# A change to a kernel

A Trainium2 kernel in raw Bass. Each change is traced through the code before it is run; then its result is given, and at the end why.

## The inputs

From the reference program:

~~~python
D_MODEL = 1024
BATCH = 1
SEQ = 256
DEPTH = 2
D_MIX = D_MODEL
S5_WIDTH = D_MIX // 2
S5_GROUP_CH = 16
S5_GROUPS = S5_WIDTH // S5_GROUP_CH
S5_STATE = 64
S5_CHUNK = 128
GLA_WIDTH = D_MIX - S5_WIDTH
GLA_HEADS = 4
GLA_DK = GLA_WIDTH // 2
GLA_HEAD_K = GLA_DK // GLA_HEADS
GLA_HEAD_V = GLA_WIDTH // GLA_HEADS
GLA_GATE_RANK = 16
GLA_GATE_TAU = 16.0
GLA_CHUNK = 64
IN_SPLITS = (S5_WIDTH, S5_WIDTH + GLA_DK, S5_WIDTH + 2 * GLA_DK, S5_WIDTH + 2 * GLA_DK + GLA_WIDTH, S5_WIDTH + 2 * GLA_DK + 2 * GLA_WIDTH)
IN_COLS = S5_WIDTH + 2 * GLA_DK + 2 * GLA_WIDTH + GLA_GATE_RANK
D_FF = 7 * D_MODEL // 2
N_EXPERTS = 8
TOP_K = 2
N_DENSE = (DEPTH + 1) // 2
N_MOE = DEPTH // 2
DN_ALPHA = (2.0 * DEPTH) ** 0.25
DN_BETA = (8.0 * DEPTH) ** -0.25
N_MOD = 6
MOD_STD = 0.1
LN_EPS = 1e-5
RMS_EPS = 1e-6
CHUNK = 64
Q_BLOCK = 128
N_MEM = 256
EPS = 1e-6
DA_HEADS = 4
DA_DIM = 64
DA_VDIM = 2 * DA_DIM
SB_HEADS = 4
SB_DIM = 64
MLA_HEADS = 4
MLA_NOPE = 64
MLA_ROPE = 32
MLA_V = 64
def setup_inputs(seed=0):
    out = dict(first_inputs(seed))
    for name, value in second_inputs(seed + 1).items():
        if name != "x":
            out[name + "_2"] = value
    return out
def setup_inputs(seed=0):
    import zlib
    import numpy as np
    out = dict(_drawn_inputs(seed))
    spreads = {}
    factors = {'mod_b': 2.893,
     's5_lam_re': 64.0,
     's5_lam_im': 40.216,
     's5_log_dt': 4.942,
     's5_b_re': 25.698,
     's5_b_im': 45.076,
     's5_c_re': 8.0,
     's5_c_im': 20.488,
     's5_b_glu': 8.0,
     'gla_b_alpha': 8.0,
     'gla_head_gain': 4.893,
     'moe_b_router': 3.514,
     'mix_norm_g_2': 3.693,
     'da_q_norm_g_2': 8.0,
     'da_k_norm_g_2': 8.0,
     'da_lambda_2': 2.681,
     'da_subln_g_2': 8.0,
     'sb_out_g_2': 8.0,
     'mla_cq_norm_g_2': 8.0,
     'mla_ckv_norm_g_2': 6.389,
     'mla_q_norm_g_2': 8.0,
     'mla_k_norm_g_2': 8.0,
     'mla_out_g_2': 8.0,
     'memx_norm_g_2': 8.0,
     'mem_norm_g_2': 8.0,
     'mem_q_norm_g_2': 8.0,
     'mem_k_norm_g_2': 8.0,
     'ffn_norm_g_2': 3.627}
    for name, (base, spread) in spreads.items():
        noise = np.random.default_rng([zlib.crc32(name.encode()), seed]).standard_normal(out[name].shape)
        drawn = base * np.exp(spread * noise) if base else spread * noise
        out[name] = jnp.asarray(drawn.astype(out[name].dtype))
    for name, factor in factors.items():
        out[name] = (out[name] * factor).astype(out[name].dtype)
    return out
~~~

## The kernel

This version passes the check below. Parts that the changes do not touch are left out, as marked.

~~~python
import math
import numpy as np
import concourse.bass as bass
from concourse import mybir
from contextlib import ExitStack
F32 = mybir.dt.float32
F32R = mybir.dt.float32r
ALU = mybir.AluOpType
ACT = mybir.ActivationFunctionType
AX = mybir.AxisListType
ADD, SUB, MUL, MAX, MIN = ALU.add, ALU.subtract, ALU.mult, ALU.max, ALU.min
D, F, L = 1024, 3584, 2
NE = 8
ALPHA = (2.0 * L) ** 0.25
INC1, INC2 = 2064, 2720
NLEV = 6
RING, SLOT = 5, 2048
NCV, CV = 4, 1024
AR_N = 14848
MAGIC = 12582912.0
C1 = 6.28125
C2 = 2.0 * math.pi - 6.28125
PI_IN = 3.1415925
NEG = -1.0e30
K_ID, K_J, K_MASK = 0, 128, 256
K_IOTA = K_MASK + 7 * 128
K_OH = K_IOTA + 256
K_ROPE = K_OH + 384
K_GM = K_ROPE + 64
K_SB = K_GM + 2
K_ONE = K_SB + 128
K_UP = K_ONE + 128
K_N = K_UP + 128
def t5_buckets(rel):
    nb, exact = 16, 8
    n = np.abs(rel)
    big = exact + (np.log(np.maximum(n, 1).astype(np.float32) / np.float32(exact))
                   / np.float32(math.log(128 / exact)) * np.float32(nb - exact)).astype(np.int32)
    return (rel > 0).astype(np.int32) * nb + np.where(n < exact, n, np.minimum(big, nb - 1))
# ... lines 40 to 64 left out
    def __init__(self, eng, sem, step):
        self.eng, self.sem, self.step, self.val = eng, sem, step, 0
        self.cost, self.kind = (2.9 if step == 16 else 0.2), None
def flat(ws):
    for w in ws:
        if w is None:
            continue
        if isinstance(w, Node):
            yield w
        else:
            yield from flat(w)
class Queues:
    ENG = ("pe", "v", "a", "g", "sp")
    def __init__(self, nc, ctx, name="s_"):
        self.nc, self.ctx, self.name = nc, ctx, name
        self.sem = {e: ctx.enter_context(nc.semaphore(name + e)) for e in self.ENG}
        self.q = {e: [] for e in self.ENG}
        self.last = {e: None for e in self.ENG}
        self.held = {e: [] for e in self.ENG}
        self.nsem = 0
        self.parent = None
    def strand(self):
        s = Queues.__new__(Queues)
        s.nc, s.ctx, s.name, s.sem, s.parent = self.nc, self.ctx, self.name, self.sem, self
        s.q = {e: [] for e in self.ENG}
        s.last = dict(self.last)
        s.held = {e: list(self.held[e]) for e in self.ENG}
        return s
# ... lines 93 to 96 left out
        kind = None
# ... lines 98 to 128 left out
    def new_sem(self):
        if self.parent is not None:
            return self.parent.new_sem()
        self.nsem += 1
        return self.ctx.enter_context(self.nc.semaphore(f"{self.name}d{self.nsem}"))
    def op(self, e, fn, *ws):
        n = Node(e, self.sem[e], 1)
        waits = list(flat(ws)) + self.held[e]
        self.held[e] = []
        if e != "pe" and self.last[e] is not None:
            waits.append(self.last[e])
        self.last[e] = n
        self.q[e].append((fn, waits, n))
        return n
    def place(self, e, *ws):
        n = Node(e, self.sem[e], 1)
        self.q[e].append([None, list(flat(ws)), n])
        self.last[e] = n
        n.entry = self.q[e][-1]
        return n
    @staticmethod
    def fill(n, fn, *ws):
        n.entry[0] = fn
        n.entry[1].extend(flat(ws))
    def dma(self, e, sem, dst, src, *ws, **kw):
        n = Node(e, sem, 16)
        waits = list(flat(ws))
        if e != "sp":
            waits += self.held[e]
            self.held[e] = []
        self.q[e].append((lambda eng: eng.dma_start(dst, src, **kw), waits, n))
        return n
    def fence(self):
        ends = [self.last[e] for e in ("pe", "v", "a", "g") if self.last[e] is not None]
        for e in ("pe", "v", "a", "g"):
            self.held[e] = self.held[e] + ends
        return ends
    def optional(self, sub, flag, flag_node):
        ends = [self.last[e] for e in ("pe", "v", "a", "g") if self.last[e] is not None]
        for e in self.ENG:
            self.q[e].append(((sub, flag, flag_node), ends + [flag_node], Node(e, self.sem[e], 0)))
    def number(self):
        wanted = {id(w) for e in self.ENG for _, ws, _ in self.q[e] for w in ws}
        wanted |= {id(w) for w in self.last.values()}
        total = {}
        for e in self.ENG:
            for fn, _, n in self.q[e]:
                if fn is None:
                    n.val = total.get(id(n.sem), 0)
                elif n.step == 16 or id(n) in wanted:
                    total[id(n.sem)] = total.get(id(n.sem), 0) + n.step
                    n.val = total[id(n.sem)]
    def run(self, e, eng, known=None):
# ... lines 182 to 211 left out
        def _(eng):
            run("pe", eng)
        @block.vector
        def _(eng):
            run("v", eng)
        @block.scalar
        def _(eng):
            run("a", eng)
        @block.gpsimd
        def _(eng):
            run("g", eng)
        @block.sync
        def _(eng):
            run("sp", eng)
def build(nc, w, taps=(), stop=None):
    ctx = ExitStack()
    with ctx:
        main = Queues(nc, ctx)
        over = Queues(nc, ctx, "o_")
        class Q:
            now = main
            new_sem = staticmethod(lambda: Q.now.new_sem())
            op = staticmethod(lambda *a: Q.now.op(*a))
            dma = staticmethod(lambda *a, **k: Q.now.dma(*a, **k))
            fence = staticmethod(lambda: Q.now.fence())
        def sb(name, n):
            return ctx.enter_context(nc.sbuf_tensor(name, [128, n], F32))
        KC = sb("KC", K_N)
        X = sb("X", 2048)[:, :].rearrange("p (t n) -> p t n", t=2)
        H = sb("H", 2048)[:, :].rearrange("p (t n) -> p t n", t=2)
        def sbr(name, n):
            return ctx.enter_context(nc.sbuf_tensor(name, [128, n], F32R))[:, :]
        with nc.sbuf_tensor("HF", [128, 4096], F32) as HF:
            pass
        HTR = sbr("HTR", 4096).rearrange("p (z n) -> p z n", z=2)
        WH, WL = sbr("WH", NCV * CV), sbr("WL", NCV * CV)
        MOD = sb("MOD", 6144)
        ROWS = sb("ROWS", 4608)
        RG = sb("RG", RING * SLOT)
        PC = sb("PC", 128)[:, :].rearrange("p (n c) -> p n c", n=4)
        ST = sb("ST", 512)
        CB = sb("CB", 512)
        BLK = sb("BLK", 256)
        with nc.sbuf_tensor("AR", [128, AR_N], F32) as AR:
            pass
        ATR = sbr("ATR", 2048)
        sb("AR_rest", AR_N - 2048 - 2560)
        DER = sbr("DER", 2048)
        PTR = sbr("PTR", 512)
        PS = ctx.enter_context(nc.psum_tensor("PS", [128, 8, 512], F32))
        scratch = nc.dram_tensor("bias_scratch", (8, 384), F32, kind="Internal").ap()
        HT8 = tuple(HTR[:, z, :].rearrange("p (k n) -> p k n", k=8) for z in range(2))
        IDN = KC[:, K_ID:K_ID + 128]
        JM = KC[:, K_J:K_J + 128]
        def size(o):
            n = 1
            for d in o.shape[1:]:
                n *= d
            return n
        def took(n, cost, kind=None):
            n.cost, n.kind = cost, kind
            return n
        def V(fn, *ws):
            return Q.op("v", fn, *ws)
        def A(fn, *ws):
            return Q.op("a", fn, *ws)
        def G(fn, *ws):
            return Q.op("g", fn, *ws)
        def tt(o, a, b, op, *ws, eng="v"):
            return took(Q.op(eng, lambda e: e.tensor_tensor(o, a, b, op), *ws), 0.07 + size(o) / 960)
        def ts(o, a, s1, s2, op0, op1=None, *ws, eng="v"):
            if s2 is None:
                return took(Q.op(eng, lambda e: e.tensor_scalar(o, a, s1, None, op0), *ws), 0.07 + size(o) / 1900)
            return took(Q.op(eng, lambda e: e.tensor_scalar(o, a, s1, s2, op0, op1), *ws), 0.07 + size(o) / 1900)
        def stt(o, a, s, b, op0, op1, *ws):
            n = V(lambda e: e.scalar_tensor_tensor(out=o, in0=a, scalar=s, in1=b, op0=op0, op1=op1), *ws)
            return took(n, 0.07 + size(o) / 960)
        def red(o, a, op, *ws):
            return took(V(lambda e: e.tensor_reduce(out=o, in_=a, op=op, axis=AX.X), *ws), 0.07 + size(a) / 960)
        def cp(o, a, *ws, eng="v"):
            if eng == "a":
                return took(A(lambda e: e.activation(o, a, ACT.Copy), *ws), 0.1 + size(o) / 1200)
            return took(Q.op(eng, lambda e: e.tensor_copy(o, a), *ws), 0.07 + size(o) / 960)
        def act(o, a, f, *ws, bias=0.0, scale=1.0, acc=None):
            kind = {ACT.Copy: None, ACT.Square: None, ACT.Relu: None, ACT.Abs: None}.get(f, f)
            if acc is None:
                n = A(lambda e: e.activation(o, a, f, bias=bias, scale=scale), *ws)
                return took(n, 0.1 + size(o) / 1200, kind)
            return A(lambda e: e.activation(o, a, f, bias=bias, scale=scale, accum_out=acc), *ws)
        def rcp(o, a, *ws):
            return V(lambda e: e.reciprocal(o, a), *ws)
        def ms(o, val, *ws, eng="v"):
            return Q.op(eng, lambda e: e.memset(o, val), *ws)
        def mm(o, l, r, start, stop_, *ws):
            n = Q.op("pe", lambda e: e.matmul(o, l, r, start=start, stop=stop_), *ws)
            return took(n, 0.214 if size(r) <= 128 or r.dtype == F32R else size(r) / 600)
        def tr(o, a, perm, *ws):
            return Q.op("pe", lambda e: e.transpose(o, a, perm), *ws)
        free = [[] for _ in range(8)]
        def bank(b):
            ws, free[b] = free[b], []
            return PS[:, b, :], ws
        rot = [0]
        mine = [tuple(range(8))]
        def nextbank(banks=None):
            banks = banks or mine[0]
            rot[0] += 1
            b = banks[rot[0] % len(banks)]
            return b, *bank(b)
        ring_sem = [Q.new_sem() for _ in range(RING)]
        ring_use = [None] * RING
        ring_n = [0]
        part_n = [0]
        places = {}
        def reserve(i, pn):
            places[i] = (Q.now.place("a", pn), Q.now.place("v", pn), pn)
        class Part:
            def __init__(self, ring, kk, n, k0, ld, slot, last):
                self.ring, self.kk, self.n, self.k0, self.ld, self.slot, self.last = ring, kk, n, k0, ld, slot, last
            def begin(self):
                self.i = part_n[0]
                part_n[0] += 1
                b, m = self.i % NCV * CV, self.kk * self.n
                hi, lo = WH[:, b:b + m], WL[:, b:b + m]
                na, nv, _ = places.pop(self.i)
                src = self.ring
                Queues.fill(na, lambda e: e.activation(hi, src, ACT.Copy), self.ld)
                Queues.fill(nv, lambda e: e.tensor_tensor(lo, src, hi.bitcast(F32), SUB), na)
                if self.last:
                    ring_use[self.slot] = nv
                self.ready = nv
                self.hi = hi.rearrange("p (k n) -> p k n", k=self.kk)
                self.lo = lo.rearrange("p (k n) -> p k n", k=self.kk)
                return self
            def done(self, pn):
                reserve(self.i + NCV, pn)
        def load_raw(src, kt, n, use):
            kg = min(kt, SLOT // n)
            sv = src.rearrange("(k p) n -> p k n", p=128)
            for g in range(0, kt, kg):
                s = ring_n[0] % RING
                ring_n[0] += 1
                dst = RG[:, s * SLOT:s * SLOT + kg * n].rearrange("p (k n) -> p k n", k=kg)
                nd = Q.dma("sp", ring_sem[s], dst, sv[:, g:g + kg, :], ring_use[s])
                ring_use[s] = pn = use(g, dst, nd)
            return pn
        def hold_back():
            return [(i, places.pop(i)[2]) for i in sorted(places)]
        def resume(back):
            for i, pn in back:
                reserve(i, pn)
        def load(src, kt, n):
# ... lines 364 to 366 left out
            for g in range(0, kt, kg):
                kn = min(kg, kt - g)
                s = ring_n[0] % RING
                ring_n[0] += 1
                dst = RG[:, s * SLOT:s * SLOT + kn * n]
                nd = Q.dma("sp", ring_sem[s], dst.rearrange("p (k n) -> p k n", k=kn), sv[:, g:g + kn, :], ring_use[s])
                kk = min(kn, CV // n)
                for k in range(0, kn, kk):
                    m = min(kk, kn - k)
                    parts.append(Part(dst[:, k * n:(k + m) * n], m, n, g + k, nd, s, k + m >= kn))
            return parts
        def mm3(o, ah, al, bh, bl, start, stop_, *ws):
            mm(o, ah, bh, start, False, *ws)
            mm(o, ah, bl, False, False)
            return mm(o, al, bh, False, stop_)
        def halves(hi, lo, src, *ws):
            n1 = A(lambda e: e.activation(hi, src, ACT.Copy), *ws)
            return [n1, V(lambda e: e.tensor_tensor(lo, src, hi.bitcast(F32), SUB), n1, *ws)]
        def batch(pairs, *ws):
            s = Q.new_sem()
            n = None
            for dst, src in pairs:
                kw = {"allow_slow_non_contiguous": True} if src.ap[-1][0] != 1 else {}
                n = Q.dma("a", s, dst, src, *ws, **kw)
            return n
        out_nodes = []
        tapn = [0]
        def tap(name, ap):
            if name in taps:
                s = Q.new_sem()
                Q.fence()
                nd = Q.dma("a", s, taps[name], ap)
                out_nodes.append(nd)
                for e in ("pe", "v", "a", "g"):
                    Q.now.held[e] = Q.now.held[e] + [nd]
        def rowb(ap, n):
            return ap.partition_broadcast(128)
        cn = batch([(CB[:, 0:8], w["c"].rearrange("o (k p) -> p (o k)", p=128))])
        c0 = batch([(KC[:, :], w["consts"]), (CB[0:96, 128:256], w["mod_b"].rearrange("l (j p) -> (l j) p", p=128)),
                    (X, w["x"].rearrange("o (t p) n -> p (o t) n", p=128))])
        SMALL = sb("SMALL", 640)
        COL = SMALL[:, 0:8]
        ms(COL[:, 0:1], math.pi / 2)
        ms(COL[:, 1:2], 1.0)
        def sm(a, n):
            return SMALL[:, a:a + n]
        def rsqrt_(dst, src, scale, eps, n, *ws):
            m, t = ST[:, 0:n], ST[:, 64:64 + n]
            ts(m, src, scale, eps, MUL, ADD, *ws)
            n1 = act(t, m, ACT.Ln, Q.now.last["v"])
            n2 = act(dst, t, ACT.Exp, scale=-0.5)
            tt(t, dst, dst, MUL, n2)
            tt(t, t, m, MUL)
            ts(t, t, -0.5, 1.5, MUL, ADD)
            return tt(dst, dst, t, MUL)
        def rms(x, o, g, n, dd, gain, scr, st, ws=(), eng2="v", wg=()):
            m = 2 * n
            r = sm(st, m)
            for t in range(2):
                tt(scr[:, t], x[:, t], x[:, t], MUL, *ws)
                red(r[:, t * n:(t + 1) * n], scr[:, t], ADD)
            n3 = rsqrt_(r, r, 1.0 / dd, 1e-6, m)
            for t in range(2):
                rb = r[:, t * n:(t + 1) * n].unsqueeze(2).broadcast_to([128, n, dd])
                tt(o[:, t], x[:, t], rb, MUL)
                last = tt(o[:, t], o[:, t], gain, MUL, *wg)
            return last
        def hview(off, k):
            return tuple(HTR[:, z, off * 256:(off + k) * 256].rearrange("p (k n) -> p k n", k=k) for z in range(2))
        def transposes(src, nb, dst, ready, banks=(4, 5, 6, 7), width=128, perm=IDN, rev=False):
            last = []
            for k0 in range(0, nb, 2):
                kn = min(2, nb - k0)
                b, ps, ws = nextbank(banks)
                for k in range(kn):
                    for t in range(2):
                        c = (1 - t) if rev else t
                        pn = tr(ps[0:width, k * 256 + c * 128:k * 256 + c * 128 + 128],
                                src[:, t, (k0 + k) * width:(k0 + k + 1) * width], perm, ready, ws)
                sv = ps[0:width, 0:kn * 256].rearrange("p (k n) -> p k n", k=kn)
                if isinstance(dst, tuple):
# ... lines 448 to 452 left out
            return last
        def linear(xT, kt, wd, cols, ready, consume, banks=(4, 5, 6, 7)):
            xh, xl = xT
            for n0 in range(0, cols, 512):
# ... lines 457 to 469 left out
        def ffn(xT, ready, wg, wu, wd, nblk):
            xh, xl = xT
            SG = AR[:, 2048:3072].rearrange("p (t n) -> p t n", t=2)
            AC = AR[:, 3072:4096].rearrange("p (t n) -> p t n", t=2)
            AT = [ATR[:, z * 1024:(z + 1) * 1024].rearrange("p (k n) -> p k n", k=4) for z in range(2)]
            at_free, at_ready, ac_free = [None], [None, None], [None, None]
            first_ws = [bank(b)[1] for b in range(4)]
            def up(wx, n, b0):
                bk = [bank(b0), bank(b0 + 2)]
                for p in load(wx[:, n * 512:(n + 1) * 512], 8, 512):
                    p.begin()
                    for t in range(2):
                        tok = slice(t * 128, (t + 1) * 128)
                        for k in range(p.kk):
                            kk = p.k0 + k
                            pn = mm3(bk[t][0], xh[:, kk, tok], xl[:, kk, tok], p.hi[:, k, :], p.lo[:, k, :],
                                     kk == 0, kk == 7, ready, bk[t][1], p.ready)
                    p.done(pn)
                return bk[0][0], bk[1][0], pn
# ... lines 489 to 527 left out
        CW = SMALL[:, 256:272].rearrange("p (e t) -> p e t", t=2)
        RK = SMALL[:, 304:320].rearrange("p (e t) -> p e t", t=2)
        SEL = SMALL[:, 320:336].rearrange("p (t e) -> p t e", t=2)
        FLAG = ctx.enter_context(nc.sbuf_tensor("FLAG", [128, 1], mybir.dt.int32))[:, :]
        ACC = AR[:, 6400:8448].rearrange("p (t n) -> p t n", t=2)
        def moe(part, ready):
            nblk = 7
            SG = AR[:, 2048:3072].rearrange("p (u n) -> p u n", u=2)
            AC = AR[:, 3072:4096].rearrange("p (u n) -> p u n", u=2)
            AT = [ATR[:, z * 1024:(z + 1) * 1024].rearrange("p (u k n) -> p u k n", u=2, k=4) for z in range(2)]
            HE = [HTR[:, z, :].rearrange("p (u k n) -> p u k n", u=2, k=8) for z in range(2)]
            PP = AR[:, 4096:4608].rearrange("p (u t n) -> p u t n", u=2, t=2)
            GM = AR[:, 4608:5632].rearrange("p (g k n) -> p g k n", g=2, k=4)
            PT = PTR.rearrange("p (u n) -> p u n", u=2)
            DE = [DER[:, z * 1024:(z + 1) * 1024] for z in range(2)]
# ... lines 543 to 548 left out
            def choose(e):
                u = e % 2
                for t in range(2):
                    pp_ready[u] = ts(PP[:, u, t], slots, RK[:, e, t:t + 1], None, ALU.is_equal, None, ready, pp_free[u])
# ... lines 553 to 568 left out
            def put_back(e):
                u = e % 2
                ps, ws = bank(2)
                for t in range(2):
                    pn = tr(ps[:, t * 128:(t + 1) * 128], PP[:, u, t], IDN, pp_ready[u], ws)
                pp_free[u] = pn
                nd = cp(PT[:, u], ps[:, 0:256], pn, pt_free[u], eng="a")
                free[2] = [nd]
                pt_ready[u] = nd
            def results(e, pn):
                de_ready[0] = []
                for h in range(2):
                    c = slice(h * 512, (h + 1) * 512)
                    nd = halves(DE[0][:, c], DE[1][:, c], PS[:, h, :], pn, de_free[0])
                    de_ready[0].append(nd)
                    free[h] = nd
# ... lines 585 to 597 left out
            def down(j, e, n):
                bk = [bank(h) if n == 0 else (PS[:, h, :], None) for h in range(2)]
                for p in load(w["moe_w_down"][0, e][n * 512:(n + 1) * 512, :], 4, 1024):
                    p.begin()
                    i = p.k0
                    for h in range(2):
                        c = slice(h * 512, (h + 1) * 512)
                        pn = mm3(bk[h][0], AT[0][:, j % 2, i, :], AT[1][:, j % 2, i, :], p.hi[:, 0, c], p.lo[:, 0, c],
                                 n == 0 and i == 0, n == nblk - 1 and i == 3, at_ready[j % 2], p.ready, bk[h][1])
                    p.done(pn)
                at_free[j % 2] = pn
                return pn
            def up(wx, e, b):
                ps, ws = bank(b)
                for p in load(wx, 8, 512):
                    p.begin()
                    for k in range(p.kk):
                        kk = p.k0 + k
                        pn = mm3(ps, HE[0][:, e % 2, kk, :], HE[1][:, e % 2, kk, :], p.hi[:, k, :], p.lo[:, k, :],
                                 kk == 0, kk == 7, he_ready[e % 2], ws, p.ready)
                    p.done(pn)
                return ps, pn
# ... lines 620 to 624 left out
            for j, (e, n) in enumerate(todo):
# ... lines 626 to 634 left out
                sg_free[u] = an
                if n == 2 and e + 1 < NE:
                    choose(e + 1)
                if n == 3 and e + 1 < NE:
                    gather(e + 1)
                if n == 4 and e + 1 < NE:
                    put_back(e + 1)
                if n == 1 and e:
                    scatter(e - 1)
                if prev is not None:
                    pd = down(j - 1, *prev)
                prev = (e, n)
                ps, ws = bank(4 + 2 * u)
                for i in range(4):
                    pn = tr(ps[:, i * 128:(i + 1) * 128], AC[:, u, i * 128:(i + 1) * 128], IDN, an, ws)
                ac_free[u] = pn
                nd = halves(AT[0][:, u], AT[1][:, u], ps.rearrange("p (k n) -> p k n", k=4), pn, at_free[u])
                free[4 + 2 * u] = nd
                at_ready[u] = nd
                if n == 0 and e:
                    results(e - 1, pd)
            results(NE - 1, down(len(todo) - 1, *prev))
            scatter(NE - 1)
        def post_ln(src_ready, gt, gain, bias, rows_ready, acc=None):
            for t in range(2):
                for h in range(2):
# ... lines 661 to 665 left out
                    stt(X[:, t, c], X[:, t, c], ALPHA, H[:, t, c], MUL, ADD)
            s, ss = sm(8, 2), sm(12, 2)
            n1 = red(s, X, ADD)
            n1 = ts(s, s, -1.0 / D, None, MUL)
# ... lines 670 to 673 left out
            for t in range(2):
                stt(X[:, t], X[:, t], ss[:, t:t + 1], gain, MUL, MUL)
                n1 = tt(X[:, t], X[:, t], bias, ADD)
            return n1
        def reduce_angle(o, a, k):
            ts(k, a, 1.0 / (2.0 * math.pi), MAGIC, MUL, ADD)
            ts(k, k, MAGIC, None, SUB)
            stt(o, k, -C1, a, MUL, ADD)
            stt(o, k, -C2, o, MUL, ADD)
            return ts(o, o, PI_IN, -PI_IN, MIN, MAX)
        def s5_parameters():
            P32 = AR[0:32, 12320:14848]
            def pr(i):
                return P32[:, i * 128:(i + 1) * 128]
            LDT = P32[:, 19 * 128:19 * 128 + 2]
            pl = batch([(pr(0), w["s5_lam_re"].rearrange("l (j g) p -> (l j) (g p)", g=2)),
                        (pr(1), w["s5_lam_im"].rearrange("l (j g) p -> (l j) (g p)", g=2)),
                        (LDT, w["s5_log_dt"].rearrange("l (j g) -> (l j) g", g=2))])
            nd = act(LDT, LDT, ACT.Exp, pl)
            dtb = LDT.unsqueeze(2).broadcast_to([32, 2, 64])
            def v3(a):
                return a.rearrange("p (g q) -> p g q", g=2)
# ... lines 696 to 708 left out
            tt(pr(13), pr(13), pr(7), MUL)
            tt(pr(13), pr(13), pr(12), ADD)
            tt(pr(14), pr(6), pr(10), MUL)
            tt(pr(15), pr(0), pr(0), MUL)
            tt(pr(16), pr(1), pr(1), MUL)
            tt(pr(15), pr(15), pr(16), ADD)
            rcp(pr(15), pr(15))
            tt(pr(16), pr(13), pr(0), MUL)
            tt(pr(17), pr(14), pr(1), MUL)
            tt(pr(16), pr(16), pr(17), ADD)
            tt(pr(16), pr(16), pr(15), MUL)
            tt(pr(17), pr(14), pr(0), MUL)
            tt(pr(18), pr(13), pr(1), MUL)
            tt(pr(17), pr(17), pr(18), SUB)
            n1 = tt(pr(17), pr(17), pr(15), MUL)
            b, ps, ws = nextbank()
            for i, row in enumerate((8, 6, 16, 17)):
                pn = tr(ps[:, i * 32:(i + 1) * 32], pr(row), KC[0:32, K_ID:K_ID + 32], n1, ws)
            nd = cp(PC, ps[:, 0:128].rearrange("p (n c) -> p n c", n=4), pn)
            free[b] = [nd]
        ccol = CB[:, 0:8]
        n1 = ts(sm(16, 8), ccol, -80.0, None, MAX, None, cn)
        n1 = act(sm(16, 8), sm(16, 8), ACT.Exp, n1, scale=-1.0)
        ts(sm(16, 8), sm(16, 8), 1.0, None, ADD, None, n1)
        rcp(sm(16, 8), sm(16, 8))
        cn = tt(sm(24, 8), ccol, sm(16, 8), MUL)
        for e in ("pe", "v", "a", "g"):
            Q.now.held[e] = Q.now.held[e] + [c0]
        MC, MB = sm(400, 96), sm(496, 96)
        bk_, ps, ws = nextbank()
        pn = tr(ps[:, 0:96], CB[0:96, 128:256], KC[0:96, K_ID:K_ID + 96], ws)
        nd = cp(MB, ps[:, 0:96], pn)
        free[bk_] = [nd]
        def modulation(l, n0, n1, bk):
            ps, ws = bank(bk)
            for n in range(n0, n1):
                def use(g, wv, nd, n=n):
                    for j in range(4):
                        c = 4 * n + j
                        for k in range(wv.shape[1]):
                            pn = mm(ps[:, c:c + 1], wv[:, k, j * 128:(j + 1) * 128], sm(24 + g + k, 1),
                                    c == 4 * n0 and g + k == 0, c == 4 * n1 - 1 and g + k == 7, ws, nd, cn)
                    return pn
                pn = load_raw(w["mod_w"][l, :, n * 512:(n + 1) * 512], 8, 512, use)
            a, b = 48 * l + 4 * n0, 48 * l + 4 * n1
            nd = tt(MC[:, a:b], ps[:, 4 * n0:4 * n1], MB[:, a:b], ADD, pn)
            free[bk] = [nd]
            for i in (1, 2, 4, 5):
                if n0 <= 2 * i < n1:
                    c = 48 * l + 8 * i
                    nd = ts(MC[:, c:c + 8], MC[:, c:c + 8], 1.0, None, ADD)
            return nd
        dg_free = [None, None]
        def gate_row(l, i, dst, bk, ready):
            pn = dg_free
            for h in range(2):
                ps, ws = bank(bk)
                for k in range(4):
                    dg = ROWS[:, 3584 + 128 * (k % 2):3712 + 128 * (k % 2)]
                    nd = ts(dg, IDN, MC[:, 48 * l + 8 * i + 4 * h + k:48 * l + 8 * i + 4 * h + k + 1], None, MUL, None,
                            pn[k % 2], ready)
                    pn[k % 2] = mm(ps[:, k * 128:(k + 1) * 128], KC[:, K_ONE:K_ONE + 128], dg, True, True, nd, ws)
                nd = cp(dst[:, h * 512:(h + 1) * 512], ps, list(pn), eng="a")
                free[bk] = [nd]
            return nd
        def modulated(l, isc, ready, dst=HT8):
            out = []
            tmp_free = [None, None]
            for k0 in range(0, 8, 2):
                b, ps, ws = nextbank((4, 5, 6, 7))
                for k in range(2):
                    for t in range(2):
                        pn = tr(ps[:, k * 256 + t * 128:k * 256 + t * 128 + 128],
                                X[:, t, (k0 + k) * 128:(k0 + k + 1) * 128], IDN, ready, ws)
                u = (k0 // 2) % 2
                tmp = H[:, u, 0:512]
                for k in range(2):
                    c = 48 * l + 8 * isc + k0 + k
                    n1 = ts(tmp[:, k * 256:(k + 1) * 256], ps[:, k * 256:(k + 1) * 256], MC[:, c:c + 1],
                            MC[:, c - 8:c - 7], MUL, ADD, pn, tmp_free[u])
                free[b] = [n1]
                t3 = tmp.rearrange("p (k n) -> p k n", k=2)
                nd = halves(dst[0][:, k0:k0 + 2, :], dst[1][:, k0:k0 + 2, :], t3, n1)
                tmp_free[u] = nd
                out.append(nd)
            return out
        first = modulation(0, 0, 4, 3)
        for i in range(NCV):
            reserve(i, None)
        O_D, O_BG, O_HG, O_LMG, O_LMB = 0, 512, 1024, 1536, 2560
        for l in range(L):
            Q.fence()
            pairs = [(ROWS[:, O_D:O_D + 512], rowb(w["s5_d"][l, :], 512)),
                     (ROWS[:, O_BG:O_BG + 512], rowb(w["s5_b_glu"][l, :], 512)),
                     (ROWS[:, O_HG:O_HG + 512], rowb(w["gla_head_gain"][l, :], 512)),
                     (ROWS[:, O_LMG:O_LMG + 1024], rowb(w["ln_mix_g"][l, :], 1024)),
                     (ROWS[:, O_LMB:O_LMB + 1024], rowb(w["ln_mix_b"][l, :], 1024)),
                     (SMALL[:, 40:42], w["gla_b_alpha"][l, :].rearrange("(c p) -> p c", p=128)),
                     (ST[0:16, 128:384], w["gla_w_alpha_up"][l, :, :])]
            rows = batch(pairs)
            GTM, GTF = MOD[:, 0:1024], MOD[:, 1024:2048]
            htn = modulated(l, 1, first)
            PR = AR[:, 0:4128].rearrange("p (t n) -> p t n", t=2)
            flip = [0]
            def to_pr(t, n0, nb, ps, pn):
                flip[0] ^= 1
                return cp(PR[:, t, n0:n0 + nb], ps, pn, eng="a" if flip[0] else "v")
            linear(HT8, 8, w["w_in"][l], INC1, htn, to_pr)
            prn = [Q.now.last["a"], Q.now.last["v"]]
            tap(f"pr{l}", PR)
            Q.fence()
            back = hold_back()
            strands = [main.strand()]
            Q.now = strands[0]
            ready = modulation(l, 4, 12, 3)
            gate_row(l, 2, GTM, 3, ready)
            gate_row(l, 5, GTF, 3, ready)
            if l == 0:
                first = modulation(1, 0, 4, 3)
            strands.append(main.strand())
            Q.now = strands[1]
            mine[0] = (0, 1, 2)
            base = [4128]
            def ar(n):
                a = base[0]
                base[0] += n
                assert base[0] <= AR_N
                return AR[:, a:a + n]
            def pt(n=2):
                return ar(n * 256).rearrange("p (c n) -> p c n", c=n)
            QE = ar(NLEV * 256).rearrange("p (l n) -> p l n", l=NLEV)
            KE = ar(NLEV * 256).rearrange("p (l n) -> p l n", l=NLEV)
            qT, kT, bT, tA, tB = pt(), pt(), pt(), pt(), pt()
            QB = ar(1024).rearrange("p (o c n) -> p o c n", o=2, c=2)
            KD = ar(512).rearrange("p (t n) -> p t n", t=2)
            SMX = MOD[:, 5120:6016]
            SR = ar(256).rearrange("p (o n) -> p o n", o=2)
            STT = ar(768).rearrange("p (s c n) -> p s c n", s=3, c=2)
            ALT = ST[0:16, 384:512]
            b, ps, ws = nextbank()
            for t in range(2):
                pn = tr(ps[0:16, t * 128:(t + 1) * 128], PR[:, t, 2048:2064], IDN, prn, ws)
            nd = cp(tB[0:16, 0, :], ps[0:16, 0:256], pn)
            free[b] = [nd]
            b, ps, ws = nextbank()
            for c in range(2):
                pn = mm(ps[:, c * 256:(c + 1) * 256], ST[0:16, 128 + c * 128:256 + c * 128], tB[0:16, 0, :],
                        True, True, nd, ws, rows)
            for c in range(2):
                nd = ts(tA[:, c, :], ps[:, c * 256:(c + 1) * 256], SMALL[:, 40 + c:41 + c], None, ADD, None, pn)
            free[b] = [nd]
            n1 = act(tB, tA, ACT.Abs, nd)
            n1 = act(tB, tB, ACT.Exp, scale=-1.0)
            n1 = act(tB, tB, ACT.Ln, bias=1.0)
            n1 = ts(tA, tA, 0.0, None, MIN, None, n1)
            n1 = tt(tA, tA, tB, SUB, Q.now.last["a"])
# ... lines 865 to 871 left out
            for c in range(2):
                for t in range(2):
                    pn = tr(ps[:, c * 256 + t * 128:c * 256 + t * 128 + 128],
                            PR[:, t, 512 + c * 128:640 + c * 128], IDN, prn, ws)
            nq = act(qT, ps.rearrange("p (c n) -> p c n", c=2), ACT.Copy, pn, scale=0.125)
            free[b] = [nq]
            b, ps, ws = nextbank()
            for c in range(2):
                for t in range(2):
                    pn = tr(ps[:, c * 256 + t * 128:c * 256 + t * 128 + 128],
                            PR[:, t, 768 + c * 128:896 + c * 128], IDN, prn, ws)
            nk = cp(kT, ps.rearrange("p (c n) -> p c n", c=2), pn, eng="v")
            free[b] = [nk]
            tap(f"bT{l}", bT)
# ... lines 886 to 888 left out
                def odd(a, o=o):
                    return a.rearrange("p c (m h s) -> p (c m) h s", h=2, s=64)[:, :, o, :]
# ... lines 891 to 895 left out
            n1 = act(tA, tA, ACT.Exp, n1)
            n1 = act(sm(48, 8), bT.rearrange("p c (m s) -> p (c m) s", s=64)[:, :, 63], ACT.Exp)
            n1 = tt(tA, kT, tA, MUL, n1)
            b, ps, ws = nextbank()
            for t in range(2):
                for c in range(2):
                    pn = tr(ps[:, t * 256 + c * 128:t * 256 + c * 128 + 128], tA[:, c, t * 128:(t + 1) * 128], IDN, n1, ws)
            nkd = cp(KD, ps.rearrange("p (t n) -> p t n", t=2), pn, eng="v")
            free[b] = [nkd]
            for ch in range(3):
                r0 = (ch % 2) * 64
                for c in range(2):
                    b, ps, ws = nextbank()
                    pn = mm(ps[:, 0:256], KD[r0:r0 + 64, ch // 2, c * 128:(c + 1) * 128],
                            PR[r0:r0 + 64, ch // 2, 1024 + c * 256:1280 + c * 256], True, True, nkd, ws)
                    for hh in range(2):
                        p0 = hh * 64
                        src = ps[p0:p0 + 64, hh * 128:(hh + 1) * 128]
                        if ch == 0:
                            nd = cp(STT[p0:p0 + 64, 0, c, :], src, pn)
                        else:
                            nd = stt(STT[p0:p0 + 64, ch, c, :], STT[p0:p0 + 64, ch - 1, c, :],
# ... lines 918 to 922 left out
            for c in range(2):
                for lev in range(NLEV):
                    s = 32 >> lev
                    def blk(a):
                        return a.rearrange("p (m h s) -> p m h s", h=2, s=s)
# ... lines 928 to 933 left out
                    n3 = tt(KE[:, lev], kT[:, c], tB[:, lev % 2], MUL)
                po, wo_ = bank(0)
                for t in range(2):
                    tok = slice(t * 128, (t + 1) * 128)
                    for hh in range(2):
                        h, p0 = 2 * c + hh, hh * 64
                        b1, b2 = 1, 2
                        p1, w1 = bank(b1)
                        p2, w2 = bank(b2)
                        for lev in range(7):
                            pp, off = (p1, lev * 128) if lev < 4 else (p2, (lev - 4) * 128)
                            kk = KE[p0:p0 + 64, lev, tok] if lev < 6 else kT[p0:p0 + 64, c, tok]
                            qq = QE[p0:p0 + 64, lev, tok] if lev < 6 else qT[p0:p0 + 64, c, tok]
                            pn = mm(pp[:, off:off + 128], kk, qq, True, True, n3, w1, w2, nk, nq)
                        pe_read = pn
                        n4 = tt(SMX[:, 0:512], p1, KC[:, K_MASK:K_MASK + 512], MUL, pn)
                        n5 = tt(SMX[:, 512:896], p2[:, 0:384], KC[:, K_MASK + 512:K_MASK + 896], MUL)
                        free[b1], free[b2] = [n4], [n5]
                        n6 = red(SR[:, hh], SMX.rearrange("p (l i) -> p i l", l=7), ADD, sr_free[hh])
                        oo = po[:, t * 256 + hh * 128:t * 256 + (hh + 1) * 128]
                        vv = PR[:, t, 1024 + h * 128:1152 + h * 128]
                        pn = mm(oo, SR[:, hh], vv, True, False, n6, wo_)
                        sr_free[hh] = pn
                        for o in range(2):
                            ch = 2 * t + o
                            if ch:
                                pn = mm(oo, QB[p0:p0 + 64, o, c, tok], STT[p0:p0 + 64, ch - 1, c, :], False, o == 1,
                                        nqb, nst)
                nd = cp(H[:, :, 512 + c * 256:768 + c * 256], po.rearrange("p (t n) -> p t n", t=2), pn, eng="a")
                free[0] = [nd]
            H4 = H[:, :, 512:1024].rearrange("p t (h n) -> p t h n", h=4)
# ... lines 965 to 982 left out
            BM = MOD[:, 2048:4096].rearrange("p (z j n) -> p z j n", z=2, j=4)
# ... lines 984 to 987 left out
            BD = AR[:, 13344:14368].rearrange("p (z j g h) -> p z j g h", z=2, j=16, g=2)
# ... lines 989 to 994 left out
            def cc(i):
                return PC[:, i, l * 16:(l + 1) * 16].unsqueeze(2).broadcast_to([128, 16, 16])
# ... lines 997 to 1006 left out
            BT_ = BM[:, :, :, 0:128]
            CT_ = BM[:, :, :, 128:256]
# ... lines 1009 to 1028 left out
            def quad(a, i):
                return a[:, i * 1024:(i + 1) * 1024].rearrange("p (j n) -> p j n", j=4)
            CO, SI, T1, T2 = (quad(HF[:, :], i) for i in range(4))
            VR, VI = (quad(AR[:, 12320:14368], i) for i in range(2))
# ... lines 1033 to 1035 left out
            def swap(a):
                return a.rearrange("p (i b) n -> p b i n", b=2)
# ... lines 1038 to 1081 left out
            Y = H[:, :, 0:512]
# ... lines 1083 to 1102 left out
            yn = transposes(Y, 4, yT, n1, banks=(6, 7))
            def glu(t, n0, nb, ps, pn):
                n1 = tt(W1[:, t], ps, ROWS[:, O_BG:O_BG + 512], ADD, pn)
                n2 = ts(W1[:, t], W1[:, t], -80.0, None, MAX)
                n2 = act(W1[:, t], W1[:, t], ACT.Exp, n2, scale=-1.0)
                ts(W1[:, t], W1[:, t], 1.0, None, ADD, None, n2)
                rcp(W1[:, t], W1[:, t])
                tt(Y[:, t], Y[:, t], W1[:, t], MUL)
                return n1
# ... lines 1112 to 1115 left out
            Q.fence()
            def matmul_out(ready, wd, kt, src=HT8):
                for h in range(2):
                    bk = [bank(2 * t + h) for t in range(2)]
# ... lines 1120 to 1138 left out
            else:
                RW = AR[:, 8448:8512].rearrange("p (k e) -> p k e", k=8)
                RWR = [ATR[:, z * 64:(z + 1) * 64].rearrange("p (k e) -> p k e", k=8) for z in range(2)]
                RB = AR[:, 8512:8520]
# ... lines 1143 to 1152 left out
                    def r8(i):
                        return AR[:, 8528 + i * 8:8536 + i * 8]
# ... lines 1155 to 1175 left out
                UP, ONE = KC[:, K_UP:K_UP + 128], KC[:, K_ONE:K_ONE + 128]
# ... lines 1177 to 1223 left out
        R_MIX, R_MX, R_FF = 0, 1024, 2048
        R_DQ, R_DK, R_LP, R_SUB, R_SBO, R_CQ, R_CKV = 3072, 3136, 3200, 3456, 3584, 3648, 3904
        R_MQ, R_MK, R_MO, R_EQ, R_EK = 4032, 4128, 4224, 4288, 4352
        TB = MOD[:, 0:2048].rearrange("p (h n) -> p h n", h=8)
        KMT = MOD[:, 2048:2560].rearrange("p (c n) -> p c n", c=2)
        VM = MOD[:, 2560:3072].rearrange("p (t n) -> p t n", t=2)
        MEMG = MOD[:, 3072:4096]
        def gains(ap, n, d):
            return ap.unsqueeze(1).broadcast_to([128, n, d])
        if stop is None:
# ... lines 1234 to 1241 left out
        for l in range(L if stop is None else 0):
# ... lines 1243 to 1262 left out
            def view(a, n):
                return a.rearrange("p t (n d) -> p t n d", n=n)
            SCR = AR[:, 12800:14848].rearrange("p (t n) -> p t n", t=2)
            PR = AR[:, 0:5440].rearrange("p (t n) -> p t n", t=2)
            rms(view(H, 1), view(H, 1), None, 1, 1024, MEMG.unsqueeze(1), view(SCR, 1), 64, ws=(rows,))
            mt = transposes(H, 8, HT8, Q.now.last["v"])
            def to_kv(t, n0, nb, ps, pn):
                cp(PR[:, t, 0:256], ps[:, 0:256], pn)
                return cp(VM[:, t, :], ps[:, 256:512])
# ... lines 1272 to 1278 left out
            flip = [0]
            def to_pr(t, n0, nb, ps, pn):
                flip[0] ^= 1
                return cp(PR[:, t, n0:n0 + nb], ps, pn, eng="a" if flip[0] else "v")
# ... lines 1283 to 1286 left out
            def ar(n):
                a = base[0]
                base[0] += n
                assert base[0] <= 12800
                return AR[:, a:a + n]
            ET = ar(2048).rearrange("p (m n) -> p m n", m=8)
            AM = ar(1024).rearrange("p (m n) -> p m n", m=4)
            AT2 = ar(1024).rearrange("p (u n) -> p u n", u=4)
            rest = base[0]
            ORDER = (0, 2, 1, 3)
            def by_head(a):
                return a.rearrange("p (a b n) -> p b a n", a=2, b=2)
            def scores(t, maps, wdt, qf, kf, bias, per, bk):
                outs = []
                for i, m in enumerate(maps):
                    if i % per == 0:
                        b = bk[i // per]
                        ps, ws = bank(b)
                    o = ps[:, (i % per) * wdt:(i % per + 1) * wdt]
                    pn = mm(o, qf(m, t), kf(m, wdt), True, not bias, ws)
                    if bias:
                        pn = mm(o, JM, TB[:, m, 128 - 128 * t:128 - 128 * t + wdt], False, True)
                    outs.append((b, o))
                return outs, pn
            def softmax_rows(t, outs, pn, wdt, mask, st, per):
# ... lines 1312 to 1327 left out
                return su, n2
            def pv(t, a_of, n, kb, v_of, dv, po, ready, wo_, vready=None):
                for i in range(n):
                    b, ps, ws = nextbank((4, 5))
# ... lines 1332 to 1363 left out
            def head64(T):
                return lambda m, sl: T[(m % 2) * 64:(m % 2) * 64 + 64, m // 2, sl]
# ... lines 1366 to 1388 left out
            VRV = ar(512).rearrange("p (t n) -> p t n", t=2)
            Z, LG = ET[:, 0:4], ET[:, 4:8]
            CS = ar(1024).rearrange("p (m n) -> p m n", m=4)
# ... lines 1392 to 1439 left out
            KQ = AR[:, 0:1536].rearrange("p (z t n) -> p z t n", z=2, t=2)
            VV = AR[:, 1536:2048].rearrange("p (t n) -> p t n", t=2)
            cqT, ckT = hview(0, 2), hview(2, 1)
            KR = ar(64).rearrange("p (t n) -> p t n", t=2)
# ... lines 1444 to 1451 left out
            qv, kv_ = view(KQ[:, 0], 4), view(KQ[:, 1], 4)
            def to_q(t, n0, nb, ps, pn):
                return cp(KQ[:, 0, t, :], ps, pn)
            def to_k(t, n0, nb, ps, pn):
                p4 = ps.rearrange("p (h n) -> p h n", h=4)
                cp(kv_[:, t, :, 0:64], p4[:, :, 0:64], pn)
                cp(kv_[:, t, :, 64:96], KR[:, t, :].unsqueeze(1).broadcast_to([128, 4, 32]))
                return cp(VV[:, t, :].rearrange("p (h n) -> p h n", h=4), p4[:, :, 64:128])
# ... lines 1460 to 1469 left out
                    def s4(i):
                        return SCR[:, 0, i * 64:(i + 1) * 64].rearrange("p (h n) -> p h n", h=4)
# ... lines 1472 to 1481 left out
            def attend(qf, kf, wdt_of, v_of, hcol, mask):
                for t in range(2):
                    wdt = wdt_of(t)
                    outs, pn = scores(t, ORDER, wdt, qf, kf, False, 2, (0, 1))
                    su, en = softmax_rows(t, outs, pn, wdt, mask, 64, 2)
                    bo, po, wo_ = nextbank((6, 7))
                    pn = pv(t, lambda i: ET[:, i], 4, wdt // 128, v_of, 64, po, en, wo_)
                    nd = tt(by_head(H[:, t, hcol:hcol + 256]), po[:, 0:256].rearrange("p (b a n) -> p b a n", a=2, b=2),
                            su.rearrange("p (b a) -> p b a", a=2).unsqueeze(3).broadcast_to([128, 2, 2, 64]), MUL, pn)
                    free[bo] = [nd]
                    Q.fence()
# ... lines 1493 to 1499 left out
            def add_to_x(pn):
                for t in range(2):
                    for h in range(2):
                        c = slice(h * 512, (h + 1) * 512)
                        nd = tt(X[:, t, c], X[:, t, c], PS[:, 2 * t + h, :], ADD, pn)
                        free[2 * t + h] = [nd]
                return nd
# ... lines 1507 to 1509 left out
            Q.fence()
            def to_mq(t, n0, nb, ps, pn):
                return cp(PR[:, t, 0:256], ps, pn)
            linear(HT8, 8, g_("w_mem_q"), 256, htn, to_mq)
# ... lines 1514 to 1543 left out
_INS = ['x', 'c', 'mod_w', 'mod_b', 'w_in', 'w_out', 's5_lam_re', 's5_lam_im', 's5_log_dt', 's5_b_re', 's5_b_im',
# ... lines 1545 to 1551 left out
def kernel(**inputs):
# ... lines 1553 to 1558 left out
    for name, a in host.items():
        arrays[f"in_{name}"] = a
        args[name] = nc.dram_tensor(f"in_{name}", a.shape, mybir.dt.from_np(a.dtype), kind="ExternalInput").ap()
    args["out"] = nc.dram_tensor("out_0", (1, 256, D), F32, kind="ExternalOutput").ap()
# ... lines 1563 to 1566 left out
~~~

## The check

Each version is built for the chip and then run in the instruction-level simulator with its race detector on. The run must end, and the outputs must be finite and agree with the reference within bounds. A version can fail by a data race, a semaphore race, a deadlock, NaN or inf, wrong values, a read of memory that it has not written, or a refusal by the build. The simulator fills memory that was never written with NaN and refuses most reads of bytes that still belong to an earlier tile.

## Change 1, to the kernel above

~~~diff
--- before.py
+++ after.py
@@ -259,6 +259,7 @@
         DER = sbr("DER", 2048)
         PTR = sbr("PTR", 512)
         PS = ctx.enter_context(nc.psum_tensor("PS", [128, 8, 512], F32))
+        mrow = nc.dram_tensor("mod_rows", (2, 6144), F32, kind="Internal").ap()
         scratch = nc.dram_tensor("bias_scratch", (8, 384), F32, kind="Internal").ap()
         HT8 = tuple(HTR[:, z, :].rearrange("p (k n) -> p k n", k=8) for z in range(2))
         IDN = KC[:, K_ID:K_ID + 128]
@@ -304,7 +305,7 @@
             return Q.op(eng, lambda e: e.memset(o, val), *ws)
         def mm(o, l, r, start, stop_, *ws):
             n = Q.op("pe", lambda e: e.matmul(o, l, r, start=start, stop=stop_), *ws)
-            return took(n, 0.214 if size(r) <= 128 or r.dtype == F32R else size(r) / 600)
+            return took(n, 0.214 if size(r) <= 128 or r.dtype == F32R else size(r) / 590)
         def tr(o, a, perm, *ws):
             return Q.op("pe", lambda e: e.transpose(o, a, perm), *ws)
         free = [[] for _ in range(8)]
@@ -739,38 +740,43 @@
         pn = tr(ps[:, 0:96], CB[0:96, 128:256], KC[0:96, K_ID:K_ID + 96], ws)
         nd = cp(MB, ps[:, 0:96], pn)
         free[bk_] = [nd]
+        row_free = [None] * 4
         def modulation(l, n0, n1, bk):
-            ps, ws = bank(bk)
+            sent = Q.new_sem()
             for n in range(n0, n1):
-                def use(g, wv, nd, n=n):
-                    for j in range(4):
-                        c = 4 * n + j
-                        for k in range(wv.shape[1]):
-                            pn = mm(ps[:, c:c + 1], wv[:, k, j * 128:(j + 1) * 128], sm(24 + g + k, 1),
-                                    c == 4 * n0 and g + k == 0, c == 4 * n1 - 1 and g + k == 7, ws, nd, cn)
+                ps, ws = bank(bk)
+                def use(g, wv, nd):
+                    for k in range(wv.shape[1]):
+                        pn = mm(ps[0:1, :], sm(24 + g + k, 1), wv[:, k, :], g + k == 0, g + k == 7, ws, nd, cn)
                     return pn
                 pn = load_raw(w["mod_w"][l, :, n * 512:(n + 1) * 512], 8, 512, use)
+                row = MOD[0:1, (n % 4) * 512:(n % 4 + 1) * 512]
+                nd = cp(row, ps[0:1, :], pn, row_free[n % 4], eng="a")
+                free[bk] = [nd]
+                out = row_free[n % 4] = Q.dma("a", sent, mrow[l:l + 1, n * 512:(n + 1) * 512], row, nd)
+            return out
+        def mod_columns(l, n0, n1, bk, sent):
             a, b = 48 * l + 4 * n0, 48 * l + 4 * n1
-            nd = tt(MC[:, a:b], ps[:, 4 * n0:4 * n1], MB[:, a:b], ADD, pn)
+            m = b - a
+            nd = batch([(ST[0:m, 384:512], mrow[l, n0 * 512:n1 * 512].rearrange("(j p) -> j p", p=128))],
+                       sent, mc_free[0])
+            ps, ws = bank(bk)
+            mc_free[0] = pn = tr(ps[:, 0:m], ST[0:m, 384:512], KC[0:m, K_ID:K_ID + m], nd, ws)
+            nd = tt(MC[:, a:b], ps[:, 0:m], MB[:, a:b], ADD, pn)
             free[bk] = [nd]
-            for i in (1, 2, 4, 5):
+            for i in (1, 4):
                 if n0 <= 2 * i < n1:
                     c = 48 * l + 8 * i
                     nd = ts(MC[:, c:c + 8], MC[:, c:c + 8], 1.0, None, ADD)
             return nd
-        dg_free = [None, None]
-        def gate_row(l, i, dst, bk, ready):
-            pn = dg_free
-            for h in range(2):
-                ps, ws = bank(bk)
-                for k in range(4):
-                    dg = ROWS[:, 3584 + 128 * (k % 2):3712 + 128 * (k % 2)]
-                    nd = ts(dg, IDN, MC[:, 48 * l + 8 * i + 4 * h + k:48 * l + 8 * i + 4 * h + k + 1], None, MUL, None,
-                            pn[k % 2], ready)
-                    pn[k % 2] = mm(ps[:, k * 128:(k + 1) * 128], KC[:, K_ONE:K_ONE + 128], dg, True, True, nd, ws)
-                nd = cp(dst[:, h * 512:(h + 1) * 512], ps, list(pn), eng="a")
-                free[bk] = [nd]
-            return nd
+        mc_free, gate_free = [None], [None]
+        def gate_row(l, i, dst, sent):
+            bias = ROWS[:, 3584:4608]
+            rd = batch([(dst, rowb(mrow[l, i * 1024:(i + 1) * 1024], 1024)),
+                        (bias, rowb(w["mod_b"][l, i * 1024:(i + 1) * 1024], 1024))], sent, gate_free[0])
+            tt(dst, dst, bias, ADD, rd)
+            gate_free[0] = ts(dst, dst, 1.0, None, ADD)
+            return gate_free[0]
         def modulated(l, isc, ready, dst=HT8):
             out = []
             tmp_free = [None, None]
@@ -792,7 +798,7 @@
                 tmp_free[u] = nd
                 out.append(nd)
             return out
-        first = modulation(0, 0, 4, 3)
+        first = mod_columns(0, 0, 4, 3, modulation(0, 0, 4, 3))
         for i in range(NCV):
             reserve(i, None)
         O_D, O_BG, O_HG, O_LMG, O_LMB = 0, 512, 1024, 1536, 2560
@@ -820,11 +826,12 @@
             back = hold_back()
             strands = [main.strand()]
             Q.now = strands[0]
-            ready = modulation(l, 4, 12, 3)
-            gate_row(l, 2, GTM, 3, ready)
-            gate_row(l, 5, GTF, 3, ready)
+            sent = modulation(l, 4, 12, 3)
+            mod_columns(l, 6, 10, 3, sent)
             if l == 0:
-                first = modulation(1, 0, 4, 3)
+                first = mod_columns(1, 0, 4, 3, modulation(1, 0, 4, 3))
+            gate_row(l, 2, GTM, [sent, *row_free])
+            gate_row(l, 5, GTF, None)
             strands.append(main.strand())
             Q.now = strands[1]
             mine[0] = (0, 1, 2)
~~~

### Trace

1. The hunks, in order.
   - New DRAM tensor `mrow` (2, 6144).
   - `mm` cost divisor changes from 600 to 590.
   - `modulation`: now a [1,512] product into `ps[0:1, :]` of bank `bk`, an `eng="a"` copy to a row in `MOD[0:1, 0:2048]`, and a store to `mrow`. All stores of one call share one new semaphore `sent`. `row_free` has four entries.
   - `mod_columns`: reads `mrow` back into `ST[0:m, 384:512]`, transposes it into bank `bk` and adds `MB` into `MC`.
   - `gate_row`: broadcasts from `mrow` and `mod_b` into GTM or GTF and `ROWS[:, 3584:4608]`.
   - The first call is wrapped in `mod_columns`.
   - Strand 0 now issues the modulation of n=4..11, columns 6..10, for l=0 the modulation of layer 1 n=0..3, then the gate rows.

2. Cost divisor. In `mm`, `took` changes only `n.cost`. It may move the merge of strands (weave is left out), but no operand or wait changes.

3. Is the new product legal and complete? lhsT is `sm(24 + g + k, 1)`, [128,1], and rhs is `wv[:, k, :]`, [128,512] F32. The output is one partition by 512 fp32, exactly one bank. `load_raw` gives kg = min(8, 2048//512) = 4, so there are two groups, g=0 and g=4. `start` is at g+k=0 and stop at g+k=7. Each n begins with its own start and `bank(bk)` carries the wait on the previous copy, since `free[bk] = [nd]`. The accumulation is whole, and the copy reads only partition 0, which was written.

4. Are the columns right? `mrow[l, n0*512:n1*512]` viewed as (j p) has 4(n1-n0) rows of 128. For (0,4) m=16, a=0, b=16: shift at 0..7 and scale at 8..15, with i=1 adding 1.0. For (6,10) m=16, a=48l+24, b=48l+40: i=3 and i=4, with 6<=8<10 adding 1.0 at i=4. The removed i=2 and i=5 are gates. `gate_row` now adds bias and 1.0 itself over 1024 columns from i*1024. The values agree.

5. Definition order. `mc_free` and `gate_free` are bound before `first = mod_columns(...)`, so the closures find them. `bias` occupies ROWS 3584:4608, inside the allocated 4608 and above O_LMB+1024=3584. For the second gate row, `gate_free[0]` is the vector node that follows the first row's use of `bias`, so the overwrite waits.

6. The first call, `modulation(0, 0, 4, 3)`. All `row_free` are None. Copies n=0..3 write rows 0..3. Four stores on `sent` number 16, 32, 48, 64, by `total[...] + n.step` in `number`. `out` is the n=3 store, value 64, and `mod_columns` issues its read only after 64. All four stores are then complete, so this use is sound.

7. Strand 0, l=0, `modulation(0, 4, 12, 3)` with a fresh semaphore, call it S. Copies n=4..7 wait on the old semaphore's 16, 32, 48, 64. That one is already fully settled, since the scalar queue's `mod_columns` DMA waited for 64 earlier. Stores on S:
   - n=4: row 0, value 16
   - n=5: row 1, value 32
   - n=6: row 2, value 48
   - n=7: row 3, value 64

8. Middle trip n=8. The copy is `nd = cp(row, ps[0:1, :], pn, row_free[n % 4], eng="a")` with `row_free[0]` the n=4 store, so it waits for S >= 16. Does anything make that mean the n=4 store? The stores of n=5, 6 and 7 have been issued from the same queue before this copy. Each waits only on its copy: `Q.dma("a", sent, ..., row, nd)`. None waits for the previous store. `Queues.dma` adds only held waits, and no node between n=4 and n=8 waits on S. Four DMAs on one semaphore are therefore outstanding at a wait for 16.

9. Can other increments meet it? The Trainium skill's DMA page says a DMA runs on up to 16 engines that finish independently, that completion is not FIFO per issuing engine, and that two DMAs in flight sharing a semaphore can satisfy an earlier wait through the later one's increments. Here the increments of n=5..7 can carry S to 16 while the n=4 store still reads row 0. The copy for n=8 would then overwrite MOD[0:1, 0:512] under that store. Trips n=9, 10, 11 repeat this at 32, 48, 64, with further stores outstanding.

10. Could the data path close it? `pn` for n=8 depends on weight loads in ring slots and on bank 3, freed by the copy of n=7. That chain reaches the copies and matmuls, not the completion of any store on S. The ring semaphores are separate: each slot's next load waits for a reader that itself waited for the previous load. `batch` shares a semaphore, but its consumers wait for the final total. Neither pattern has an intermediate wait among outstanding DMAs. The body of run is left out; the printed node and `number` give a plain threshold on S.

11. The rest of strand 0. `mod_columns(l, 6, 10, 3, sent)` waits for 128 on S, the whole total. The layer 1 call then finds `row_free` values 80..128 on S, settled. Its four stores have a new semaphore. `gate_row(l, 2, GTM, [sent, *row_free])` waits up to 64 there, all complete, before overwriting MOD 0:1024. GTF follows through `gate_free[0]`, and the `mrow` columns it reads are complete after S reached 128.

12. ST overlap. `ALT = ST[0:16, 384:512]` names the same bytes as the new staging area and belongs to strand 1. No printed line reads or writes ALT; lines 865 to 871 are left out, so nothing is claimed. `rsqrt_` uses ST 0:128 and the alpha weights use 128:384, both clear. The second staging read waits for `mc_free[0]`, the transpose of the first.

13. Weighing. Shapes, values and space close. The fault is the wait at n=8 in `modulation(l, 4, 12, 3)`, which each layer reaches: a threshold of 16 on a semaphore with four unordered stores in flight. The overwrite of the row is a data race that follows from it. The ambiguous wait is met first and is present in the structure whatever the timing. A report of a semaphore race is expected, with a data race on the MOD row as the next candidate.

Verdict before the run: it fails with a semaphore race (chance of passing: 6 in 100).

### Result

The version failed with a semaphore race.

~~~text
SemaphoreRace: Activation (I-27971) waits for semaphore $120 s_d11 >= 16, which can be met by Activation (I-27919) (incremented it to 16) and also by Activation (I-27965) (incremented it to 64): on hardware the wait may pass after either.
~~~

## Trying a fix

Steps 8, 9 and 13 found this fault. The wait `$120 s_d11 >= 16` is the n=8 copy's on `row_free[0]`; I-27919's 16 fits the n=4 store, I-27965's 64 the n=7 store. A repair needs one semaphore per row, with readers of `mrow` waiting on all four.

~~~diff
--- before.py
+++ after.py
@@ -742,6 +742,6 @@
         free[bk_] = [nd]
         row_free = [None] * 4
+        row_sem = [Q.new_sem() for _ in range(4)]
         def modulation(l, n0, n1, bk):
-            sent = Q.new_sem()
             for n in range(n0, n1):
                 ps, ws = bank(bk)
@@ -754,6 +754,6 @@
                 nd = cp(row, ps[0:1, :], pn, row_free[n % 4], eng="a")
                 free[bk] = [nd]
-                out = row_free[n % 4] = Q.dma("a", sent, mrow[l:l + 1, n * 512:(n + 1) * 512], row, nd)
-            return out
+                row_free[n % 4] = Q.dma("a", row_sem[n % 4], mrow[l:l + 1, n * 512:(n + 1) * 512], row, nd)
+            return list(row_free)
         def mod_columns(l, n0, n1, bk, sent):
             a, b = 48 * l + 4 * n0, 48 * l + 4 * n1
~~~

Each row's store now follows a copy that waited for that row's previous store, so one store per semaphore is outstanding and every threshold is unambiguous. `flat` accepts the returned list, and its four nodes cover all stores of a call. Four semaphores replace the four made by the four calls, so the count is unchanged. The remaining risk is a hidden clash on `ST[0:m, 384:512]` or `ROWS[:, 3584:4608]` in left-out lines; a pass is likelier. Chance of passing: 83 in 100.

The patched version passed the check.

The run confirms that the row-store waits now satisfy the check; the patched version was not run on a chip. The patch cures the fault: a row's next store follows a copy that waited for that row's previous one. The four row buffers and their rotation stay; only the per-call semaphore is given up. That a repair needs one semaphore per row was too strict: on the shared semaphore, stores that each waited for the store before them would meet the rule as well. The `size(r) / 590` hunk was not tested alone, so the pass does not prove it separately.

## Why change 1 failed

The message's rule is about order: for DMAs that share a semaphore, as these stores do, an increment that a wait did not count must come after that wait, or after the increments that the wait counted. The n=7 store's increment came after neither. The Trainium skill's DMA page gives the reason in step 9. Before the change, `modulation` summed into PSUM columns and added `MB` straight into `MC`; it sent no row to DRAM, so no row buffer had to wait for a store. By the same page a chip could be harmed too: row 0 overwritten while the n=4 store still reads it, giving wrong modulation values (not run).

The trace in hindsight. The forecast before the first run was right, and by the right cause; steps 7 to 9 decided it and hold. Step 9's data race on the MOD row was not reported; it has the same root, and the patched version passed without it. Step 12 rested on left-out lines for `ALT`; the patched version stages through the same `ST[0:m, 384:512]`, so that doubt closes for the checker. Step 10 took the wait as a plain threshold without seeing the body of run, which the message bears out.

To carry over. When a change sends several DMAs on one semaphore and reuses their source buffers in rotation, check whether any wait asks for an intermediate count while later DMAs on that semaphore can be in flight. Waiting for the full total is sound; a wait for one store in the middle is safe only where every increment it does not count is ordered after the wait or after the stores it counts. A semaphore per buffer is one way to get that order.
